# A change to a kernel

A Trainium2 kernel in Tile. Each change is traced through the code before it is run; then its result is given, and at the end why.

## The inputs

From the reference program:

~~~python
D_MODEL = 1024
BATCH = 1
SEQ = 1024
DEPTH = 1
ATT_HEADS = 8
HEAD_DIM = 64
D_ATT = ATT_HEADS * HEAD_DIM
Q_BLOCK = 128
ATT_SCALE = HEAD_DIM ** -0.5
FORGET_BIAS_MEAN = 2.0
D_CONV = 256
CONV_WIDTH = 31
POOL_WINDOWS = (2, 4, 8, 16)
N_POOL = len(POOL_WINDOWS)
POOL_GROUP = 64
D_POOL = N_POOL * POOL_GROUP
D_MIX = D_ATT + D_CONV + D_POOL
D_IN = 3 * D_ATT + ATT_HEADS + 2 * D_CONV + D_POOL
D_FF = 2816
FFN_CONV_WIDTH = 3
EPS = 1e-6
NEG = -1e30
kernel_name = 'hybrid_fox_conformer_pool_block'
_drawn_inputs = setup_inputs
def setup_inputs(seed: int = 0) -> dict:
    key = jax.random.key(seed)
    ks = jax.random.split(key, 20)
    f32 = jnp.float32
    L = DEPTH
    def nrm(k, shape, scale):
        return jax.random.normal(k, shape, f32) * scale
    return {
        'x': nrm(ks[0], (BATCH, SEQ, D_MODEL), 1.0),
        'norm1_g': 1.0 + nrm(ks[1], (L, D_MODEL), 0.02),
        'w_in': nrm(ks[2], (L, D_MODEL, D_IN), D_MODEL ** -0.5),
        'b_f': FORGET_BIAS_MEAN + nrm(ks[3], (L, ATT_HEADS), 0.5),
        'q_norm_g': 1.0 + nrm(ks[4], (L, HEAD_DIM), 0.02),
        'k_norm_g': 1.0 + nrm(ks[5], (L, HEAD_DIM), 0.02),
        'conv_dw_w': nrm(ks[6], (L, CONV_WIDTH, D_CONV), CONV_WIDTH ** -0.5),
        'conv_dw_b': nrm(ks[7], (L, D_CONV), 0.02),
        'conv_ln_g': 1.0 + nrm(ks[8], (L, D_CONV), 0.02),
        'conv_ln_b': nrm(ks[9], (L, D_CONV), 0.02),
        'conv_pw_w': nrm(ks[10], (L, D_CONV, D_CONV), D_CONV ** -0.5),
        'pool_w': nrm(ks[11], (L, N_POOL, POOL_GROUP, POOL_GROUP), POOL_GROUP ** -0.5),
        'pool_scale': 1.0 + nrm(ks[12], (L, D_POOL), 0.1),
        'w_out': nrm(ks[13], (L, D_MIX, D_MODEL), D_MIX ** -0.5),
        'norm2_g': 1.0 + nrm(ks[14], (L, D_MODEL), 0.02),
        'w_up': nrm(ks[15], (L, D_MODEL, 2 * D_FF), D_MODEL ** -0.5),
        'ffn_dw_w': nrm(ks[16], (L, FFN_CONV_WIDTH, 2 * D_FF), FFN_CONV_WIDTH ** -0.5),
        'w_down': nrm(ks[17], (L, D_FF, D_MODEL), D_FF ** -0.5),
    }
def setup_inputs(seed=0):
    import zlib
    import numpy as np
    out = dict(_drawn_inputs(seed))
    spreads = {}
    factors = {'norm1_g': 3.933,
     'q_norm_g': 8.0,
     'k_norm_g': 8.0,
     'conv_dw_b': 4.931,
     'conv_ln_g': 26.554,
     'conv_ln_b': 24.68,
     'norm2_g': 4.339}
    for name, (base, spread) in spreads.items():
        noise = np.random.default_rng([zlib.crc32(name.encode()), seed]).standard_normal(out[name].shape)
        drawn = base * np.exp(spread * noise) if base else spread * noise
        out[name] = __import__('jax').numpy.asarray(drawn.astype(out[name].dtype))
    for name, factor in factors.items():
        out[name] = (out[name] * factor).astype(out[name].dtype)
    return out
~~~

## The kernel

This version passes the check below.

~~~python
from contextlib import ExitStack
import concourse.bass as bass
import concourse.tile as tile
from concourse import mybir
from concourse.masks import make_identity
from concourse._compat import with_exitstack
F32 = mybir.dt.float32
F32R = mybir.dt.float32r
BF16 = mybir.dt.bfloat16
AF = mybir.ActivationFunctionType
ALU = mybir.AluOpType
AX = mybir.AxisListType
PSUM = bass.MemoryType.PSUM
P = 128
S = 1024
D = 1024
NT = S // P
KT = D // P
H = 8
DH = 64
D_IN = 2312
C_V, C_A, C_B, C_P = 1024, 1544, 1800, 2056
D_FF = 2816
NF = D_FF // P
CW = 31
PAD = CW - 1
EPS = 1e-6
BIG = 1e30
PC_G1, PC_CB, PC_LG, PC_LB, PC_PS = 0, 8, 10, 12, 14
PC_QG, PC_KG, PC_DW, PC_FW, PC_BF = 16, 17, 18, 80, 212
PC_N = 220
@with_exitstack
def tile_hybrid_block(ctx: ExitStack, tc: tile.TileContext, x: bass.AP, xT: bass.AP, prm: bass.AP,
                      g2: bass.AP, w_in: bass.AP, conv_pw: bass.AP, pool_w: bass.AP, w_out: bass.AP,
                      w_up: bass.AP, w_down: bass.AP, out: bass.AP):
    nc = tc.nc
    left = dict(side="left")
    right = dict(side="right")
    def split(dst_hi, dst_lo, src, lo=None):
        nc.scalar.copy(out=dst_hi, in_=src)
        (lo or nc.vector).tensor_tensor(out=dst_lo, in0=src, in1=dst_hi.bitcast(F32), op=ALU.subtract)
    def mm3(ps, a_hi, a_lo, b_hi, b_lo, first, last, more=False):
        nc.tensor.matmul(ps, a_hi, b_hi, start=first, stop=False, skip_group_check=more)
        nc.tensor.matmul(ps, a_hi, b_lo, start=False, stop=False, skip_group_check=more)
        nc.tensor.matmul(ps, a_lo, b_hi, start=False, stop=last, skip_group_check=more)
    const = ctx.enter_context(tc.tile_pool(name="const", bufs=1, **left))
    mxa = ctx.enter_context(tc.tile_pool(name="mxa", bufs=2, **left))
    s8 = ctx.enter_context(tc.tile_pool(name="s8", bufs=6, **right))
    par = const.tile([P, PC_N], F32, name="par")
    nc.sync.dma_start(out=par, in_=prm)
    def pc(col):
        return par[:, col:col + 1]
    ident = const.tile([P, P], F32, name="ident")
    make_identity(nc, ident)
    sel = const.tile([64, H], F32R, name="sel")
    nc.vector.tensor_tensor(out=sel, in0=ident[0:64, 0:8], in1=ident[0:64, 32:40], op=ALU.add)
    ident_b = const.tile([P, P], BF16, name="ident_b")
    nc.vector.tensor_copy(out=ident_b, in_=ident)
    mask_b = const.tile([P, P], BF16, name="mask_b")
    nc.gpsimd.memset(mask_b, 0.0)
    nc.gpsimd.affine_select(out=mask_b, in_=mask_b, pattern=[[-1, P]], compare_op=ALU.is_ge, fill=BIG, base=0,
                            channel_multiplier=1)
    nhalf = const.tile([P, H], F32, name="nhalf")
    nc.vector.memset(nhalf, -0.5)
    nqg = const.tile([P, 1], F32, name="nqg")
    nc.vector.tensor_scalar(out=nqg, in0=pc(PC_QG), scalar1=-(DH ** -0.5), scalar2=None, op0=ALU.mult)
    def rsqrt(dst, ss, n, cols):
        nc.gpsimd.tensor_scalar(out=dst, in0=ss, scalar1=1.0 / n, scalar2=EPS, op0=ALU.mult, op1=ALU.add)
        nc.gpsimd.tensor_tensor(out=dst, in0=dst, in1=nhalf[:, 0:cols], op=ALU.pow)
    cum_ctx = ExitStack()
    cumx = cum_ctx.enter_context(tc.tile_pool(name="cump", bufs=1, **right)).tile([64, S], F32R, name="cumx")
    rstd = const.tile([P, NT], F32, name="rstd")
    pa = ExitStack()
    hp = pa.enter_context(tc.tile_pool(name="hp", bufs=1, **left))
    wp = pa.enter_context(tc.tile_pool(name="wp", bufs=16, **left))
    tp_ = pa.enter_context(tc.tile_pool(name="tp_", bufs=3, **left))
    pa2 = ExitStack()
    rp = pa2.enter_context(tc.tile_pool(name="rp", bufs=5, **right))
    sp = pa2.enter_context(tc.tile_pool(name="sp", bufs=2, **right))
    psS_ctx = ExitStack()
    psS = psS_ctx.enter_context(tc.tile_pool(name="psS", bufs=2, space=PSUM))
    pmm = pa.enter_context(tc.tile_pool(name="pmm", bufs=4, space=PSUM))
    ptp = pa.enter_context(tc.tile_pool(name="ptp", bufs=2, space=PSUM))
    def raw(shape, name):
        t = rp.tile([P, 1056], F32, name=name, tag="raw")
        return t[0:shape[0], 0:shape[1]]
    def mmps():
        return pmm.tile([P, 512], F32, name="mm", tag="mm")
    def tpps():
        return ptp.tile([P, 512], F32, name="tp", tag="tp")
    hT = [[hp.tile([P, S], F32R, name=f"h{p}_{k}") for k in range(KT)] for p in "hl"]
    hhi, hlo = hT
    def load_xT(k):
        xr = raw((P, S), "xr")
        if k > 0:
            nc.sync.dma_start(out=xr, in_=xT[k * P:(k + 1) * P, :])
        for half in range(2):
            sl = slice(half * 512, half * 512 + 512)
            if k == 0:
                nc.sync.dma_start(out=xr[:, sl], in_=xT[0:P, sl])
            nc.scalar.activation(out=hhi[k][:, sl], in_=xr[:, sl], func=AF.Copy, scale=pc(PC_G1 + k))
            nc.vector.scalar_tensor_tensor(out=hlo[k][:, sl], in0=xr[:, sl], scalar=pc(PC_G1 + k),
                                           in1=hhi[k][:, sl].bitcast(F32), op0=ALU.mult, op1=ALU.subtract)
    wt = {}
    def load_w(k, c0, widths, lo=None):
        n = sum(widths)
        wr = raw((P, n), "wr")
        nc.sync.dma_start(out=wr, in_=w_in[k * P:(k + 1) * P, c0:c0 + n])
        o = 0
        for w in widths:
            t = wp.tile([P, 2, 264], F32R, name="w", tag="w")
            split(t[:, 0, 0:w], t[:, 1, 0:w], wr[:, o:o + w], lo)
            wt[(c0 + o, k)] = t
            o += w
    mcp = [mxa.tile([P, 4, 512], F32, name=f"mcp{g}", tag="mx") for g in range(2)]
    u = s8.tile([P, 2, 1056], F32, name="u", tag="s8")
    acc = s8.tile([P, 2, 1056], F32, name="acc", tag="s8")
    vv = [s8.tile([P, 2112], F32, name=f"v{i}", tag="s8")[:, 0:2048].rearrange("p (t c) -> p t c", t=NT)
          for i in range(2)]
    rb = s8.tile([P, 2112], F32, name="rb", tag="s8")[:, 0:S]
    put = s8.tile([P, 2, 1056], F32, name="pu", tag="s8")
    xst = [v.rearrange("p t c -> p (t c)")[:, a * D:(a + 1) * D] for v in vv for a in range(2)]
    pd = sp.tile([P, 2, 16], F32, name="pd", bufs=1)
    pw_hl = sp.tile([P, 2, 2, P], F32R, name="pw_hl", bufs=1)
    cw_hl = sp.tile([P, 2, 2, 256], F32R, name="cw_hl", bufs=1)
    fgt = sp.tile([P, NT, H], F32, name="fgt", bufs=1)
    nc.vector.memset(u[:, :, 0:PAD], 0.0)
    feats = [("b", 0), ("a", 0), ("b", 1), ("a", 1), ("p", 0), ("p", 1)]
    c_of = {"a": C_A, "b": C_B, "p": C_P}
    def feat_mm(ps, f, k, half):
        kind, i = f
        t = wt[(c_of[kind], k)]
        sl = slice(half * 512, half * 512 + 512)
        ws = slice(i * P, (i + 1) * P)
        mm3(ps, t[:, 0, ws], t[:, 1, ws], hhi[k][:, sl], hlo[k][:, sl], k == 0, k == KT - 1)
    def feat_evac(pss, f, half):
        kind, i = f
        sl = slice(half * 512, half * 512 + 512)
        if kind == "b":
            ub = u[:, i, PAD + half * 512:PAD + half * 512 + 512]
            nc.vector.tensor_tensor(out=ub, in0=pss, in1=rb[:, sl], op=ALU.mult)
            nc.scalar.activation(out=ub, in_=ub, func=AF.Sigmoid)
        if kind == "a":
            ua = u[:, i, PAD + half * 512:PAD + half * 512 + 512]
            ar = raw((P, 512), "ar")
            nc.vector.tensor_tensor(out=ar, in0=pss, in1=rb[:, sl], op=ALU.mult)
            nc.gpsimd.tensor_tensor(out=ua, in0=ar, in1=ua, op=ALU.mult)
        else:
            nc.vector.tensor_tensor(out=pu[i][:, 16 + half * 512:528 + half * 512], in0=pss, in1=rb[:, sl],
                                    op=ALU.mult)
    def x_stats(t):
        xt = xst[t % 4]
        nc.sync.dma_start(out=xt, in_=x[t * P:(t + 1) * P, :])
        nc.scalar.activation(out=xt, in_=xt, func=AF.Square, accum_out=ssq[:, t:t + 1])
    ones = sp.tile([P, P], F32, name="ones", bufs=1)
    nc.vector.memset(ones, 1.0)
    ssq = sp.tile([P, NT], F32, name="ssq", bufs=1)
    pu = []
    def row_bcast(half):
        ts = slice(half * 4, half * 4 + 4)
        rsqrt(rstd[:, ts], ssq[:, ts], D, 4)
        dg = acc[:, half, 0:512]
        for j in range(4):
            nc.vector.tensor_scalar(out=dg[:, j * P:(j + 1) * P], in0=ident,
                                    scalar1=rstd[:, half * 4 + j:half * 4 + j + 1], scalar2=None, op0=ALU.mult)
        ps = tpps()
        nc.tensor.matmul(ps, ones, dg, start=True, stop=True)
        nc.vector.tensor_copy(out=rb[:, half * 512:half * 512 + 512], in_=ps)
    def pool_work():
        pos = sp.tile([P, 16], F32, name="pos", bufs=1)
        nc.gpsimd.iota(pos, pattern=[[1, 16]], base=1, channel_multiplier=0,
                       allow_small_or_imprecise_dtypes=True)
        invw = sp.tile([P, 2], F32, name="invw", bufs=1)
        for g, w in enumerate((2, 4, 8, 16)):
            rows = slice((g % 2) * 64, (g % 2) * 64 + 64)
            nc.vector.tensor_scalar(out=pd[rows, g // 2, :], in0=pos[rows], scalar1=float(w), scalar2=None,
                                    op0=ALU.min)
            nc.vector.memset(invw[rows, g // 2:g // 2 + 1], 1.0 / w)
        nc.vector.reciprocal(out=pd, in_=pd)
        for i in range(2):
            cur = pu[i]
            for s in range(2 if i == 0 else 4):
                sh = 1 << s
                last = s == (1 if i == 0 else 3)
                nxt = raw((P, 1056), "pn")
                nc.vector.memset(nxt[:, 0:16], 0.0)
                rows = slice(64, P) if last else slice(0, P)
                nc.vector.tensor_tensor(out=nxt[rows, 16:16 + S], in0=cur[rows, 16:16 + S],
                                        in1=cur[rows, 16 - sh:16 - sh + S], op=ALU.add)
                if last:
                    nc.vector.tensor_copy(out=nxt[0:64, 16:16 + S], in_=cur[0:64, 16:16 + S])
                cur = nxt
                yield
            ui = pu[i][:, 16:16 + S]
            m16 = sp.tile([P, 16], F32, name="m16")
            nc.vector.tensor_tensor(out=m16, in0=cur[:, 16:32], in1=pd[:, i, :], op=ALU.mult)
            nc.vector.tensor_tensor(out=m16, in0=m16, in1=ui[:, 0:16], op=ALU.subtract)
            d = raw((P, S), "d")
            nc.vector.scalar_tensor_tensor(out=d, in0=cur[:, 16:16 + S], scalar=invw[:, i:i + 1], in1=ui,
                                           op0=ALU.mult, op1=ALU.subtract)
            nc.vector.tensor_copy(out=d[:, 0:16], in_=m16)
            yield
            for half in range(2):
                dhl = sp.tile([P, 2, 512], F32R, name="dhl", tag="shl")
                split(dhl[:, 0], dhl[:, 1], d[:, half * 512:half * 512 + 512])
                ps = tpps()
                mm3(ps, pw_hl[:, 0, i, :], pw_hl[:, 1, i, :], dhl[:, 0], dhl[:, 1], True, True)
                nc.vector.tensor_scalar(out=mcp[half][:, 2 + i, :], in0=ps, scalar1=pc(PC_PS + i), scalar2=None,
                                        op0=ALU.mult)
                yield
    def taps(c):
        for half in range(2):
            o = half * 512
            a = acc[:, c, o:o + 512]
            nc.vector.tensor_scalar(out=a, in0=u[:, c, o:o + 512], scalar1=pc(PC_DW + c * CW),
                                    scalar2=pc(PC_CB + c), op0=ALU.mult, op1=ALU.add)
            yield
            for j in range(1, CW):
                nc.vector.scalar_tensor_tensor(out=a, in0=u[:, c, o + j:o + j + 512],
                                               scalar=pc(PC_DW + c * CW + j), in1=a, op0=ALU.mult, op1=ALU.add)
                yield
    def conv_tail(half):
        o = half * 512
        yt = raw((P, S), "y").rearrange("p (t c) -> p t c", t=4)
        for t in range(4):
            ps = tpps()
            for c in range(2):
                nc.tensor.transpose(out=ps[:, c * P:(c + 1) * P], in_=acc[:, c, o + t * P:o + (t + 1) * P],
                                    identity=ident)
            st = sp.tile([P, 6], F32, name="st")
            nc.vector.bn_stats(out=st, in_=ps[:, 0:256])
            mv = sp.tile([P, 2], F32, name="mv")
            nc.vector.bn_aggr(out=mv, in_=st)
            rs = sp.tile([P, 1], F32, name="rs")
            rsqrt(rs, mv[:, 1:2], 1.0, 1)
            nc.vector.tensor_scalar(out=yt[:, t, :], in0=ps[:, 0:256], scalar1=mv[:, 0:1], scalar2=rs, op0=ALU.subtract,
                                    op1=ALU.mult)
            yield
        shl = []
        for c in range(2):
            ps = tpps()
            for t in range(4):
                nc.tensor.transpose(out=ps[:, t * P:(t + 1) * P], in_=yt[:, t, c * P:(c + 1) * P], identity=ident)
            sf = raw((P, 512), "sf")
            nc.scalar.activation(out=sf, in_=ps, func=AF.Silu, scale=pc(PC_LG + c), bias=pc(PC_LB + c))
            s_ = sp.tile([P, 2, 512], F32R, name="s_", tag="shl")
            split(s_[:, 0], s_[:, 1], sf)
            shl.append(s_)
            yield
        for n in range(2):
            ps = tpps()
            for c in range(2):
                mm3(ps, cw_hl[:, 0, c, n * P:(n + 1) * P], cw_hl[:, 1, c, n * P:(n + 1) * P],
                    shl[c][:, 0], shl[c][:, 1], c == 0, c == 1)
            nc.vector.tensor_copy(out=mcp[half][:, n, :], in_=ps)
            yield
    def side_work():
        yield from taps(0)
        yield from taps(1)
        yield from conv_tail(0)
        yield from conv_tail(1)
        yield from pool_work()
    bg = side_work()
    def step(n):
        for _ in range(n):
            next(bg, None)
    early, late = feats[:2], feats[2:]
    fps = {(f, half): mmps() if f[0] == "a" else psS.tile([P, 512], F32, name="s", tag="s")
           for f in early for half in range(2)}
    for k in range(KT):
        load_w(k, C_A, (256, 256))
        load_xT(k)
        for f in early:
            for half in range(2):
                feat_mm(fps[f, half], f, k, half)
    for t in range(NT):
        x_stats(t)
    for k in range(KT):
        load_w(k, C_P, (256,), nc.gpsimd)
    pu += [put[:, i, :] for i in range(2)]
    for i in range(2):
        nc.vector.memset(pu[i][:, 0:16], 0.0)
    for half in range(2):
        row_bcast(half)
    for f in early:
        for half in range(2):
            feat_evac(fps[f, half], f, half)
    for f in late:
        for half in range(2):
            ps = mmps()
            for k in range(KT):
                feat_mm(ps, f, k, half)
            feat_evac(ps, f, half)
            step(7)
    cwr = raw((P, 512), "cwr").rearrange("p (c n) -> p c n", c=2)
    nc.sync.dma_start(out=cwr, in_=conv_pw.rearrange("(c p) n -> p c n", p=P))
    split(cw_hl[:, 0], cw_hl[:, 1], cwr)
    pwr = raw((P, 256), "pwr").rearrange("p (c n) -> p c n", c=2)
    nc.vector.memset(pwr, 0.0)
    for g in range(4):
        ps_ = slice((g % 2) * 64, (g % 2) * 64 + 64)
        nc.sync.dma_start(out=pwr[ps_, g // 2, (g % 2) * 64:(g % 2) * 64 + 64], in_=pool_w[g])
    split(pw_hl[:, 0], pw_hl[:, 1], pwr)
    tok_chunks = [(C_V, 256), (C_V + 256, 264), (0, 256), (512, 256), (256, 256), (768, 256)]
    qk = {}
    def tok_mm(c0, w, t):
        ps = mmps()
        ts = slice(t * P, (t + 1) * P)
        for k in range(KT):
            w_ = wt[(c0, k)]
            mm3(ps[:, 0:w], hhi[k][:, ts], hlo[k][:, ts], w_[:, 0, 0:w], w_[:, 1, 0:w], k == 0, k == KT - 1)
        return ps
    def gate_cumsum():
        fz = sp.tile([P, NT * H], F32, name="fz", bufs=1)
        z = fgt.rearrange("p t h -> p (t h)")
        nc.vector.scalar_tensor_tensor(out=fz, in0=z, scalar=-1.0, in1=z, op0=ALU.mult, op1=ALU.max)
        nc.scalar.activation(out=fz, in_=fz, func=AF.Exp, scale=-1.0)
        nc.vector.tensor_scalar(out=fz, in0=fz, scalar1=1.0, scalar2=None, op0=ALU.add)
        nc.scalar.activation(out=fz, in_=fz, func=AF.Ln)
        nc.vector.scalar_tensor_tensor(out=fz, in0=z, scalar=0.0, in1=fz, op0=ALU.min, op1=ALU.subtract)
        lf = raw((H, S), "lf")
        for half in range(2):
            ps = tpps()
            for j in range(4):
                t = half * 4 + j
                nc.tensor.transpose(out=ps[0:H, j * P:(j + 1) * P], in_=fz[:, t * H:(t + 1) * H], identity=ident)
            nc.vector.tensor_copy(out=lf[:, half * 512:half * 512 + 512], in_=ps[0:H, :])
        cum = raw((H, S), "cum")
        nc.vector.tensor_tensor_scan(out=cum, data0=lf, data1=lf, initial=0.0, op0=ALU.add, op1=ALU.min)
        nc.vector.memset(cumx.bitcast(F32), 0.0)
        nc.vector.tensor_copy(out=cumx[0:H], in_=cum)
        nc.vector.tensor_tensor(out=cumx[32:32 + H], in0=cum, in1=cumx[0:H].bitcast(F32), op=ALU.subtract)
    qkT = {}
    qkp_ctx = ExitStack()
    rows = [slice(0, 64), slice(64, 128)]
    def prep_pair(pr, bank):
        ch, off = pr // 2, (pr % 2) * P
        tl = []
        for e in range(2):
            tl.append([qkp.tile([P, S], F32R, name=n, tag=n) for n in ("qT", "kh", "kl")])
            qkT[2 * pr + e] = tl[e]
        for src in range(2):
            for half in range(2):
                ps = bank()
                sl = slice(half * 512, half * 512 + 512)
                for j in range(4):
                    nc.tensor.transpose(out=ps[:, j * P:(j + 1) * P],
                                        in_=qk[src, ch][:, half * 4 + j, off:off + P], identity=ident)
                for e in range(2):
                    r, o = rows[e], rows[1 - e]
                    qT, kh, kl = tl[e]
                    hi, lo, gain = (qT, qT, nqg[r]) if src == 0 else (kh, kl, par[r, PC_KG:PC_KG + 1])
                    ro = o if src == 0 else r
                    nc.scalar.activation(out=hi[r, sl], in_=ps[r, :], func=AF.Copy, scale=gain)
                    nc.vector.scalar_tensor_tensor(out=lo[ro, sl], in0=ps[r, :], scalar=gain,
                                                   in1=hi[r, sl].bitcast(F32), op0=ALU.mult, op1=ALU.subtract)
                    if src == 1:
                        for t in (kh, kl):
                            nc.sync.dma_start(out=t[o, sl].bitcast(F32), in_=t[r, sl].bitcast(F32))
                yield
    for k in range(KT):
        load_w(k, C_V, (256, 264), nc.gpsimd)
    for ci, (c0, w) in enumerate(tok_chunks):
        if ci >= 2:
            dst = s8.tile([P, 2112], F32, name="qk", tag="s8")[:, 0:2048].rearrange("p (t c) -> p t c", t=NT)
            qk[ci % 2, (ci - 2) // 2] = dst
        if ci == 4:
            for _ in bg:
                pass
            pa2.close()
            qkp = qkp_ctx.enter_context(tc.tile_pool(name="qkp", bufs=3, **right))
            bg = prep_pair(0, tpps)
        for t in range(NT):
            ps = tok_mm(c0, w, t)
            if ci + 2 < len(tok_chunks):
                load_w(t, tok_chunks[ci + 2][0], (256,), nc.gpsimd)
            if ci < 2:
                nc.scalar.activation(out=vv[ci][:, t, :], in_=ps[:, 0:256], func=AF.Copy, scale=rstd[:, t:t + 1])
                if ci == 1:
                    nc.vector.scalar_tensor_tensor(out=fgt[:, t, :], in0=ps[:, 256:264],
                                                   scalar=rstd[:, t:t + 1],
                                                   in1=par[:, PC_BF:PC_BF + H], op0=ALU.mult, op1=ALU.add)
                step(3)
            else:
                sq = tp_.tile([P, DH], F32, name="sq")
                ss = tp_.tile([P, 4], F32, name="ss")
                for e in range(4):
                    nc.scalar.activation(out=sq, in_=ps[:, e * DH:(e + 1) * DH], func=AF.Square,
                                         scale=rstd[:, t:t + 1], accum_out=ss[:, e:e + 1])
                rsqrt(ss, ss, DH, 4)
                nc.gpsimd.tensor_scalar(out=ss, in0=ss, scalar1=rstd[:, t:t + 1], scalar2=None, op0=ALU.mult)
                nc.vector.tensor_tensor(out=dst[:, t, :].rearrange("p (h d) -> p h d", d=DH),
                                        in0=ps[:, 0:256].rearrange("p (h d) -> p h d", d=DH),
                                        in1=ss[:, :, None].broadcast_to([P, 4, DH]), op=ALU.mult)
                step(3 if ci < 4 else 1)
        if ci == 1:
            gate_cumsum()
    for _ in bg:
        pass
    pa.close()
    mxb = ctx.enter_context(tc.tile_pool(name="mxb", bufs=4, **left))
    matt = [mxb.tile([P, 4, 512], F32, name=f"matt{g}", tag="mx") for g in range(2)]
    pb = ExitStack()
    bp = pb.enter_context(tc.tile_pool(name="bp", bufs=2, **left))
    psT = pb.enter_context(tc.tile_pool(name="psT", bufs=3, space=PSUM))
    psX = pb.enter_context(tc.tile_pool(name="psX", bufs=1, space=PSUM))
    psF = pb.enter_context(tc.tile_pool(name="psF", bufs=2, space=PSUM))
    def xbank():
        return psX.tile([P, 512], F32, name="px", tag="px")
    def fbank():
        return psF.tile([P, 512], F32, name="f", tag="f")
    hd = {}
    def prep_head(h):
        vhl = bp.tile([P, NT, P], F32R, name="vhl")
        src = vv[h // 4][:, :, (h % 4) * DH:(h % 4) * DH + DH]
        split(vhl[:, :, 0:DH], vhl[:, :, DH:P], src, nc.gpsimd)
        ck = bp.tile([P, S], F32, name="ck")
        for half in range(2):
            ps = fbank()
            sl = slice(half * 512, half * 512 + 512)
            nc.tensor.matmul(ps, sel[:, h:h + 1].broadcast_to([64, P]), cumx[:, sl], start=True, stop=True)
            nc.scalar.copy(out=ck[:, sl], in_=ps)
        hd[h] = (vhl, ck)
    pr_t = {}
    def scores(h, g):
        qT, kh, kl = qkT[h]
        vhl, ck = hd[h]
        for i in (2 * g, 2 * g + 1):
            n = (i + 1) * P
            pt = bp.tile([P, 256 * (g + 1)], F32, name=f"p{g}", bufs=2)
            m = bp.tile([P, 2], F32, name="m", bufs=8)
            init = 3e38
            for c0 in range(0, n, 512):
                c1 = min(n, c0 + 512)
                ps = psS.tile([P, 512], F32, name="s", tag="s")
                for b, part in enumerate((kh, kl)):
                    nc.tensor.matmul(ps[:, 0:c1 - c0], qT[:, i * P:(i + 1) * P], part[:, c0:c1], start=b == 0,
                                     stop=b == 1 and c1 < n)
                if c1 == n:
                    nc.tensor.matmul(ps[:, n - P - c0:n - c0], ident_b, mask_b, start=False, stop=True)
                mc = m[:, c0 // 512:c0 // 512 + 1]
                nc.vector.tensor_tensor_reduce(out=pt[:, c0:c1], in0=ps[:, 0:c1 - c0], in1=ck[:, c0:c1], scale=1.0,
                                               scalar=init, op0=ALU.add, op1=ALU.min, accum_out=mc)
                init = mc
            l = bp.tile([P, 2], F32, name="l", bufs=8)
            nc.scalar.activation(out=pt[:, 0:n], in_=pt[:, 0:n], func=AF.Exp, scale=-1.0, bias=init,
                                 accum_out=l[:, 0:1])
            nc.vector.reciprocal(out=l[:, 1:2], in_=l[:, 0:1])
            nc.gpsimd.tensor_tensor(out=pt[:, 0:n], in0=pt[:, 0:n], in1=l[:, 1:2].broadcast_to([P, n]), op=ALU.mult)
            pr_t[h, i] = pt
    def values(h, g):
        vhl, ck = hd[h]
        p0, p1 = pr_t[h, 2 * g], pr_t[h, 2 * g + 1]
        po = xbank()
        for jj in range(g + 1):
            ps = psT.tile([P, 512], F32, name="t", tag="t")
            j0, j1 = 2 * jj, 2 * jj + 1
            srcs = [(p0, j0), (p1, j0), (p1, j1)] if jj == g else [(p0, j0), (p1, j0), (p0, j1), (p1, j1)]
            for a, (p, j) in enumerate(srcs):
                nc.tensor.transpose(out=ps[:, a * P:(a + 1) * P], in_=p[:, j * P:(j + 1) * P], identity=ident)
            n = len(srcs) * P
            pt = bp.tile([P, 2, 512], F32R, name="pt", bufs=4)
            split(pt[:, 0, 0:n], pt[:, 1, 0:n], ps[:, 0:n])
            c = 512 - n if jj == g else 0
            for b in range(2):
                if jj == 0 and b == 1:
                    pt0 = pt
                else:
                    nc.tensor.matmul(po[:, 0:256], vhl[:, j0, :], pt[:, b, 0:256], start=jj + b == 0, stop=False)
                nc.tensor.matmul(po[:, c:256], vhl[:, j1, :], pt[:, b, 256:n], start=False, stop=False)
        nc.tensor.matmul(po[:, 0:256], vhl[:, 0, :], pt0[:, 1, 0:256], start=False, stop=True)
        r = slice((h % 2) * 64, (h % 2) * 64 + 64)
        tmp = bp.tile([P, 256], F32, name="at")
        nc.scalar.copy(out=tmp[r, :], in_=po[64:128, 0:256])
        o = (g % 2) * 256
        nc.vector.tensor_tensor(out=matt[g // 2][r, h // 2, o:o + 256], in0=po[0:64, 0:256], in1=tmp[r, :], op=ALU.add)
    x2 = [None] * 4
    wo = {}
    def load_wo(half, k0, pool, bufs=2):
        sl = slice(half * 512, half * 512 + 512)
        for a in range(2):
            t = s8.tile([P, 2112], F32R, name="wo", tag="s8")[:, 0:2048].rearrange("p (k a n) -> p k a n", k=2, a=2)
            for b in range(2):
                k = k0 + 2 * a + b
                wr = pool.tile([P, 512], F32, name="wor", bufs=bufs)
                nc.sync.dma_start(out=wr, in_=w_out[k * P:(k + 1) * P, sl])
                split(t[:, b, 0], t[:, b, 1], wr, nc.gpsimd)
                wo[k, half] = t[:, b]
    def x2_slice(t, half):
        return x2[t // 2][:, (t % 2) * D + half * 512:(t % 2) * D + half * 512 + 512]
    def mix_mm(ps, m, half, k0):
        for n in range(4):
            w = wo[k0 + n, half]
            mm3(ps, m[:, 0, n, :], m[:, 1, n, :], w[:, 0], w[:, 1], n == 0, n == 3)
    def mix_out(g, half):
        for t in range(4 * g, 4 * g + 4):
            m = bp.tile([P, 2, 4, P], F32R, name="ms", bufs=1)
            o = (t % 4) * P
            split(m[:, 0], m[:, 1], mcp[g][:, :, o:o + P], nc.gpsimd)
            xr = bp.tile([P, 512], F32, name="wor")
            sl = slice(half * 512, half * 512 + 512)
            nc.sync.dma_start(out=xr, in_=x[t * P:(t + 1) * P, sl])
            ps = fbank()
            mix_mm(ps, m, half, 4)
            nc.vector.tensor_tensor(out=x2_slice(t, half), in0=ps, in1=xr, op=ALU.add)
            yield
    def mix_work():
        x2[0] = mxb.tile([P, 2048], F32, name="x2", tag="mx")
        x2[1] = mxb.tile([P, 2048], F32, name="x2", tag="mx")
        load_wo(0, 4, bp)
        yield from mix_out(0, 0)
        while not prep_done[0]:
            yield
        load_wo(1, 4, bp)
        yield from mix_out(0, 1)
        x2[2] = mxa.tile([P, 2048], F32, name="x2", tag="mx")
        x2[3] = s8.tile([P, 2112], F32, name="x2s", tag="s8")[:, 0:2048]
        yield from mix_out(1, 0)
        load_wo(0, 0, bp)
        yield from mix_out(1, 1)
    prep_done = [False]
    fill = mix_work()
    stages = [(h, g) for h in range(H) for g in (3, 0, 2, 1)]
    LOOK = 3
    prep_head(0)
    for st in stages[:LOOK]:
        scores(*st)
    pp = None
    for n, (h, g) in enumerate(stages):
        if n % 4 == 0 and h + 1 < H:
            prep_head(h + 1)
        if n + LOOK < len(stages):
            scores(*stages[n + LOOK])
        if n % 8 == 1 and h + 2 < H:
            pp = prep_pair(h // 2 + 1, fbank)
        if pp is not None:
            next(pp, None)
            prep_done[0] |= h == 5 and n % 8 == 7
        values(h, g)
        if n >= 4 and (n % 2 == 0 or prep_done[0]):
            next(fill, None)
    for _ in fill:
        pass
    pb.close()
    psS_ctx.close()
    qkp_ctx.close()
    cum_ctx.close()
    mlp = ExitStack()
    hp2 = mlp.enter_context(tc.tile_pool(name="hp2", bufs=8, **left))
    wx = mlp.enter_context(tc.tile_pool(name="wx", bufs=1, **left))
    ps_ctx = ExitStack()
    psE = ps_ctx.enter_context(tc.tile_pool(name="psE", bufs=1, space=PSUM))
    pcx = ExitStack()
    cp = pcx.enter_context(tc.tile_pool(name="cp", bufs=2, **left))
    psC = pcx.enter_context(tc.tile_pool(name="psC", bufs=2, space=PSUM))
    psD = pcx.enter_context(tc.tile_pool(name="psD", bufs=2, space=PSUM))
    x2d = tc.dram_tile([NT, P, D], F32, name="x2d")
    gd = tc.dram_tile([NF, P, S], F32, name="gd")
    def slot(pool, tag, name, dtype=F32):
        n = 2112 if tag == "s8" else 2048
        return pool.tile([P, n], dtype, name=name, tag=tag)[:, 0:2048].rearrange("p (q n) -> p q n", q=4)
    def hx(name, dtype=F32):
        return slot(hp2, "hx", name, dtype)
    hq = {q: hx(f"h{q}") for q in ("11", "21")}
    T = {q: (hx(f"t{q}h", F32R), hx(f"t{q}l", F32R)) for q in ("11", "21")}
    hq.update({q: hx(f"h{q}") for q in ("12", "22")})
    g2b = cp.tile([P, D], F32, name="g2b", bufs=1)
    nc.sync.dma_start(out=g2b, in_=g2)
    ms = {}
    def mix_att(t, half):
        g, o = t // 4, (t % 4) * P
        if half == 0:
            ms[t] = cp.tile([P, 2, 4, P], F32R, name="ms", bufs=3)
            split(ms[t][:, 0], ms[t][:, 1], matt[g][:, :, o:o + P])
        ps = psC.tile([P, 512], F32, name="c", tag="c")
        mix_mm(ps, ms[t], half, 0)
        xs = x2_slice(t, half)
        nc.vector.tensor_tensor(out=xs, in0=ps, in1=xs, op=ALU.add)
    raws, hl = {}, {}
    def load_up(f):
        raws[f] = slot(wx, "wx", "wur")
        nc.sync.dma_start(out=raws[f], in_=w_up[f].rearrange("p q k n -> p q (k n)"))
    def split_raw(f):
        hi = slot(mxb, "mx", "wuh", F32R)
        lo = slot(mxb, "mx", "wul", F32R)
        split(hi[:, 0:3], lo[:, 0:3], raws[f][:, 0:3])
        hl[f] = [(hi, lo)]
    SKEW = 2
    load_up(0)
    load_wo(1, 0, cp, 4)
    for t in range(SKEW):
        mix_att(t, 0)
    for t in range(NT):
        mix_att(t, 1)
        if t + SKEW < NT:
            mix_att(t + SKEW, 0)
        xh = cp.tile([P, D], F32, name="xh")
        xs = x2[t // 2][:, (t % 2) * D:(t % 2) * D + D]
        nc.gpsimd.dma_start(out=x2d[t], in_=xs)
        ss = cp.tile([P, 1], F32, name="ss2")
        nc.scalar.activation(out=xh, in_=xs, func=AF.Square, accum_out=ss)
        rsqrt(ss, ss, D, 1)
        nc.vector.scalar_tensor_tensor(out=xh, in0=xs, scalar=ss, in1=g2b, op0=ALU.mult, op1=ALU.mult)
        for q in range(2):
            ps = psD.tile([P, 512], F32, name="d", tag="d")
            for j in range(4):
                nc.tensor.transpose(out=ps[:, j * P:(j + 1) * P], in_=xh[:, (q * 4 + j) * P:(q * 4 + j + 1) * P],
                                    identity=ident)
            ts = slice((t % 4) * P, (t % 4) * P + P)
            pq = ps.rearrange("p (k n) -> p k n", k=4)
            quad = f"{q + 1}{t // 4 + 1}"
            if quad in T:
                hi, lo = T[quad]
                split(hi[:, :, ts], lo[:, :, ts], pq)
            nc.scalar.copy(out=hq[quad][:, :, ts], in_=pq)
        if t == 3:
            split_raw(0)
    pcx.close()
    ep = mlp.enter_context(tc.tile_pool(name="ep", bufs=4, **left))
    psO = ps_ctx.enter_context(tc.tile_pool(name="psO", bufs=1, space=PSUM))
    def ex(name, dtype=F32):
        return slot(ep, "ep", name, dtype)
    def sub(out, a, b):
        nc.vector.tensor_tensor(out=out, in0=a, in1=b, op=ALU.subtract)
    ws = {}
    def add_sums(f):
        r = raws[f]
        s = ws[f] = ex("ws")
        nc.vector.tensor_tensor(out=s[:, 0], in0=r[:, 3], in1=r[:, 2], op=ALU.add)
        sub(s[:, 1], s[:, 0], r[:, 0])
        sub(s[:, 2], r[:, 0], r[:, 3])
        sub(s[:, 3], r[:, 1], s[:, 1])
    def split_sums(f):
        hi, lo = ex("wsh", F32R), ex("wsl", F32R)
        split(hi, lo, ws[f])
        hl[f].append((hi, lo))
    def prod(ps, side, i, q, first, last):
        (hi, lo), (th, tl) = side, T[q]
        for k in range(4):
            ks = slice(k * P, k * P + P)
            mm3(ps, hi[:, i, ks], lo[:, i, ks], th[:, k], tl[:, k], first and k == 0, last and k == 3, True)
    def taps3(ac, us, e, f):
        w0 = PC_FW + (e * NF + f) * 3
        nc.scalar.activation(out=ac, in_=us, func=AF.Copy, scale=pc(w0 + 2))
        for j in (1, 2):
            nc.vector.scalar_tensor_tensor(out=ac[:, j:S], in0=us[:, 0:S - j], scalar=pc(w0 + 2 - j), in1=ac[:, j:S],
                                           op0=ALU.mult, op1=ALU.add)
    def make_T(q, src, pool, tag):
        hi, lo = slot(pool, tag, f"t{q}h", F32R), slot(pool, tag, f"t{q}l", F32R)
        split(hi, lo, src)
        T[q] = (hi, lo)
    def up(f):
        pool = (psE, psO)[f % 2]
        b1, b2, b3 = [pool.tile([P, 512], F32, name=n, tag=n) for n in ("b1", "b2", "b3")]
        raw_hl = hl[f][0]
        u = ex("u").rearrange("p (e h) n -> p e (h n)", e=2)
        ug, uv = u[:, 0], u[:, 1]
        h0, h1 = slice(0, 512), slice(512, 1024)
        prod(b1, raw_hl, 0, "11", True, True)
        nc.scalar.copy(out=ug[:, h0], in_=b1)
        prod(b2, raw_hl, 1, "21", True, True)
        nc.vector.tensor_tensor(out=ug[:, h0], in0=ug[:, h0], in1=b2, op=ALU.add)
        if f == 0:
            add_sums(0)
            split_sums(0)
            sub(hq["11"], hq["12"], hq["11"])
            make_T("1", hq["11"], s8, "s8")
            sub(hq["11"], hq["22"], hq["11"])
            make_T("2", hq["11"], s8, "s8")
            sub(hq["12"], hq["22"], hq["12"])
            make_T("3", hq["12"], s8, "s8")
            make_T("22", hq["22"], mxa, "mx")
            sub(hq["21"], hq["21"], hq["11"])
            make_T("4", hq["21"], hp2, "hx")
        sums = hl[f][1]
        prod(b1, sums, 1, "2", False, True)
        nc.scalar.copy(out=ug[:, h1], in_=b1)
        prod(b3, sums, 0, "1", True, True)
        nc.scalar.copy(out=uv[:, h1], in_=b3)
        if f + 1 < NF:
            load_up(f + 1)
            split_raw(f + 1)
            add_sums(f + 1)
        prod(b1, sums, 2, "3", False, True)
        nc.vector.tensor_tensor(out=uv[:, h1], in0=uv[:, h1], in1=b1, op=ALU.add)
        prod(b3, sums, 3, "22", False, True)
        nc.vector.tensor_tensor(out=ug[:, h1], in0=ug[:, h1], in1=b3, op=ALU.add)
        if f + 1 < NF:
            split_sums(f + 1)
        a = hx("ac").rearrange("p (e h) n -> p e (h n)", e=2)
        taps3(a[:, 0], ug, 0, f)
        nc.scalar.activation(out=a[:, 0], in_=a[:, 0], func=AF.Silu)
        prod(b1, raw_hl, 2, "4", False, True)
        nc.scalar.copy(out=uv[:, h0], in_=b1)
        taps3(a[:, 1], uv, 1, f)
        nc.gpsimd.tensor_tensor(out=a[:, 1], in0=a[:, 1], in1=a[:, 0], op=ALU.mult)
        nc.gpsimd.dma_start(out=gd[f], in_=a[:, 1])
    for f in range(NF):
        up(f)
    ps_ctx.close()
    NH = NF // 2
    psX = mlp.enter_context(tc.tile_pool(name="psX", bufs=1, space=PSUM, reuse_waits="tile"))
    X = [psX.tile([P, 512], F32, name=f"x{t}") for t in range(4)]
    Y = [psX.tile([P, 512], F32, name=f"y{t}") for t in range(4)]
    halves = (slice(0, 512), slice(512, 1024))
    def ga(dst, q, n):
        f = n + NH * (q[1] == "2")
        nc.sync.dma_start(out=dst, in_=gd[f][:, halves[q[0] == "2"]])
    def wb(dst, q, n):
        f = n + NH * (q[0] == "2")
        nc.sync.dma_start(out=dst, in_=w_down[f * P:(f + 1) * P, halves[q[1] == "2"]])
    def raw4(n):
        return slot(*((wx, "wx") if n % 3 == 0 else (ep, "ep")), "dr")
    def packed(per, count, names):
        got = []
        for n in range(count):
            if n % per == 0:
                pool, tag = next(names)
                cur = slot(pool, tag, "res")
            w = 4 // per
            got.append(cur[:, (n % per) * w:(n % per) * w + w])
        return got
    homes = iter([(s8, "s8")] * 6 + [(hp2, "hx")] * 8 + [(mxa, "mx")] * 2 + [(ep, "ep")] * 2)
    def load_acc(th, dh):
        t = slot(*next(homes), "acc")
        for j in range(4):
            nc.sync.dma_start(out=t[:, j], in_=x2d[th * 4 + j][:, halves[dh]])
        return t
    def add_to(acc, banks):
        for t in range(4):
            with tc.high_priority():
                nc.vector.tensor_tensor(out=acc[:, t], in0=acc[:, t], in1=banks[t], op=ALU.add)
    def store(acc, th, dh):
        for t in range(4):
            nc.gpsimd.dma_start(out=out[(th * 4 + t) * P:(th * 4 + t + 1) * P, halves[dh]], in_=acc[:, t])
    def step_mm(banks, h, i, first, last):
        hi, lo = h
        for t in range(4):
            ts = slice(t * P, t * P + P)
            mm3(banks[t], hi[:, i, ts], lo[:, i, ts], hi[:, i + 1], lo[:, i + 1], first, last, True)
    def hilo():
        return slot(mxb, "mx", "dh", F32R), slot(mxb, "mx", "dl", F32R)
    raw_t, st, ab, a11 = {}, [], [], []
    def load(p, n):
        r = raw_t[p, n] = slot(*raw_home[len(raw_t) % 3], "dr")
        if p == "a":
            ga(r[:, 0], "11", n)
            wb(r[:, 1], "11", n)
            ga(r[:, 2], "12", n)
            wb(r[:, 3], "21", n)
        elif p == "b":
            ga(r[:, 0], "22", n)
            ga(ab[n][:, 0], "21", n)
            wb(r[:, 1], "11", n)
            wb(ab[n][:, 1], "12", n)
            ga(a11[n][:, 0], "11", n)
            wb(r[:, 2], "22", n)
        elif p == "c":
            ga(r[:, 0], "12", n)
            wb(r[:, 1], "22", n)
        else:
            ga(r[:, 0], "22", n)
            wb(r[:, 1], "21", n)
    def prep(p, n):
        r = raw_t[p, n]
        if p == "b":
            nc.vector.tensor_tensor(out=r[:, 0], in0=r[:, 0], in1=ab[n][:, 0], op=ALU.add)
            sub(r[:, 1], ab[n][:, 1], r[:, 1])
            sub(st[n][:, 0], r[:, 0], a11[n][:, 0])
            sub(st[n][:, 1], r[:, 2], r[:, 1])
        elif p == "c":
            sub(r[:, 0], r[:, 0], st[n][:, 0])
            sub(ab[n][:, 0], a11[n][:, 0], ab[n][:, 0])
            sub(ab[n][:, 1], r[:, 1], ab[n][:, 1])
        elif p == "d":
            sub(r[:, 1], r[:, 1], st[n][:, 1])
        h = hilo()
        if p == "a":
            split(h[0], h[1], r)
        elif p == "d":
            split(h[0][:, 0:2], h[1][:, 0:2], r[:, 0:2])
        else:
            split(h[0][:, 0:2], h[1][:, 0:2], st[n] if p == "b" else ab[n])
            split(h[0][:, 2:4], h[1][:, 2:4], r[:, 0:2])
        return h
    raw_home = ((wx, "wx"), (ep, "ep"), (ep, "ep"))
    steps = [(p, n) for p in "abcd" for n in range(NH)]
    AHEAD, ready = 2, None
    for i in range(-AHEAD, len(steps)):
        if i == 0:
            st += packed(2, NH, homes)
            ab += packed(2, NH, homes)
            a11 += packed(4, NH, homes)
        if 0 <= i + AHEAD < len(steps):
            load(*steps[i + AHEAD])
        if 0 <= i + 1 < len(steps):
            ready = prep(*steps[i + 1])
        if i < 0:
            h = ready
            continue
        p, n = steps[i]
        if (p, n) == ("a", NH - 4):
            acc11 = load_acc(0, 0)
        if (p, n) == ("b", NH - 4):
            acc12 = load_acc(0, 1)
            acc22 = load_acc(1, 1)
        if (p, n) == ("d", 0):
            homes = iter([(s8, "s8")])
            acc21 = load_acc(1, 0)
        last = n == NH - 1
        step_mm(X, h, 0, (p, n) == ("a", 0), last)
        if p != "d":
            step_mm(Y, h, 2, n == 0 and p in "ab", last)
        h = ready
        if last:
            if p == "a":
                add_to(acc11, X)
                add_to(acc11, Y)
                store(acc11, 0, 0)
            elif p == "b":
                add_to(acc12, X)
                add_to(acc22, Y)
            elif p == "c":
                add_to(acc22, X)
                store(acc22, 1, 1)
                add_to(acc12, Y)
                store(acc12, 0, 1)
            else:
                add_to(acc21, X)
                store(acc21, 1, 0)
    mlp.close()
_INS = ["x", "xT", "prm", "g2", "w_in", "conv_pw", "pool_w", "w_out", "w_up", "w_down"]
_OUTS = [((1024, 1024), "float32")]
def _layout(i):
    import numpy as np
    def cols(a):
        return np.asarray(a).reshape(-1, P).T
    x = np.asarray(i["x"])[0]
    prm = np.concatenate([
        cols(i["norm1_g"][0]), cols(i["conv_dw_b"][0]), cols(i["conv_ln_g"][0]), cols(i["conv_ln_b"][0]),
        cols(i["pool_scale"][0]),
        cols(np.tile(np.asarray(i["q_norm_g"][0]), 2)), cols(np.tile(np.asarray(i["k_norm_g"][0]), 2)),
        np.asarray(i["conv_dw_w"][0]).reshape(CW, 2, P).transpose(2, 1, 0).reshape(P, 2 * CW),
        np.asarray(i["ffn_dw_w"][0]).reshape(3, 2 * NF, P).transpose(2, 1, 0).reshape(P, 6 * NF),
        np.tile(np.asarray(i["b_f"][0])[None], (P, 1)),
    ], axis=1)
    return {
        "x": x,
        "xT": x.T,
        "prm": prm,
        "g2": np.tile(np.asarray(i["norm2_g"][0])[None], (P, 1)),
        "w_in": np.asarray(i["w_in"])[0],
        "conv_pw": np.asarray(i["conv_pw_w"])[0],
        "pool_w": np.asarray(i["pool_w"])[0],
        "w_out": np.asarray(i["w_out"])[0],
        "w_up": np.asarray(i["w_up"])[0].reshape(2, 4, P, 2, NF, P)[
            np.array([0, 1, 1, 0]), :, :, np.array([0, 0, 1, 1])].transpose(3, 2, 0, 1, 4),
        "w_down": np.asarray(i["w_down"])[0],
    }
def kernel(**inputs):
    import numpy as _np
    import concourse.bacc as _bacc
    import concourse.tile as _tile
    from concourse import mybir as _mybir
    from concourse.bass_utils import run_bass_kernel_spmd as _run
    laid = _layout(inputs)
    nc = _bacc.Bacc("TRN2", target_bir_lowering=False, num_devices=1)
    arrays, args = {}, []
    for name in _INS:
        a = _np.ascontiguousarray(laid[name])
        arrays[f"in_{name}_dram"] = a
        args.append(nc.dram_tensor(f"in_{name}_dram", a.shape, _mybir.dt.from_np(a.dtype), kind="ExternalInput").ap())
    for i, (shape, dtype) in enumerate(_OUTS):
        dt = _mybir.dt.from_np(_np.dtype(dtype))
        args.append(nc.dram_tensor(f"out_{i}_dram", shape, dt, kind="ExternalOutput").ap())
    with _tile.TileContext(nc, schedule_with_timeline_sim=True) as tc:
        tile_hybrid_block(tc, *args)
    r = _run(nc, [arrays], core_ids=[0])
    got = tuple(r.results[0][f"out_{i}_dram"] for i in range(len(_OUTS)))
    return got[0].reshape(1, S, D)
~~~

## The check

Each version is built for the chip and then run in the instruction-level simulator with its race detector on. The run must end, and the outputs must be finite and agree with the reference within bounds. A version can fail by a data race, a semaphore race, a deadlock, NaN or inf, wrong values, a read of memory that it has not written, or a refusal by the build. The simulator fills memory that was never written with NaN and refuses most reads of bytes that still belong to an earlier tile. Tile gives a tile its slot at its first write; tiles of one tag take their slots in the order in which the code first writes them, while other ready work may be reordered; a deadlock over slots is found when the kernel is built.

## Change 1, to the kernel above

~~~diff
--- before.py
+++ after.py
@@ -563,7 +563,10 @@
         return slot(hp2, "hx", name, dtype)
     hq = {q: hx(f"h{q}") for q in ("11", "21")}
     T = {q: (hx(f"t{q}h", F32R), hx(f"t{q}l", F32R)) for q in ("11", "21")}
-    hq.update({q: hx(f"h{q}") for q in ("12", "22")})
+    hq.update({q: hx(f"h{q}") for q in ("2", "3")})
+    T["22"] = (slot(s8, "s8", "t22h", F32R), slot(mxa, "mx", "t22l", F32R))
+    def sub(out, a, b):
+        nc.vector.tensor_tensor(out=out, in0=a, in1=b, op=ALU.subtract)
     g2b = cp.tile([P, D], F32, name="g2b", bufs=1)
     nc.sync.dma_start(out=g2b, in_=g2)
     ms = {}
@@ -601,18 +604,28 @@
         nc.scalar.activation(out=xh, in_=xs, func=AF.Square, accum_out=ss)
         rsqrt(ss, ss, D, 1)
         nc.vector.scalar_tensor_tensor(out=xh, in0=xs, scalar=ss, in1=g2b, op0=ALU.mult, op1=ALU.mult)
+        ts = slice((t % 4) * P, (t % 4) * P + P)
+        pq = []
         for q in range(2):
             ps = psD.tile([P, 512], F32, name="d", tag="d")
             for j in range(4):
                 nc.tensor.transpose(out=ps[:, j * P:(j + 1) * P], in_=xh[:, (q * 4 + j) * P:(q * 4 + j + 1) * P],
                                     identity=ident)
-            ts = slice((t % 4) * P, (t % 4) * P + P)
-            pq = ps.rearrange("p (k n) -> p k n", k=4)
-            quad = f"{q + 1}{t // 4 + 1}"
-            if quad in T:
+            pq.append(ps.rearrange("p (k n) -> p k n", k=4))
+        if t < 4:
+            for q, quad in enumerate(("11", "21")):
                 hi, lo = T[quad]
-                split(hi[:, :, ts], lo[:, :, ts], pq)
-            nc.scalar.copy(out=hq[quad][:, :, ts], in_=pq)
+                split(hi[:, :, ts], lo[:, :, ts], pq[q])
+                nc.scalar.copy(out=hq[quad][:, :, ts], in_=pq[q])
+        else:
+            t1, t2, t3, t4 = [hq[q][:, :, ts] for q in ("11", "2", "3", "21")]
+            nc.scalar.copy(out=t3, in_=pq[0])
+            sub(t1, pq[0], t1)
+            hi, lo = T["22"]
+            split(hi[:, :, ts], lo[:, :, ts], pq[1])
+            sub(t2, pq[1], t1)
+            sub(t3, pq[1], t3)
+            sub(t4, t4, t2)
         if t == 3:
             split_raw(0)
     pcx.close()
@@ -620,8 +633,6 @@
     psO = ps_ctx.enter_context(tc.tile_pool(name="psO", bufs=1, space=PSUM))
     def ex(name, dtype=F32):
         return slot(ep, "ep", name, dtype)
-    def sub(out, a, b):
-        nc.vector.tensor_tensor(out=out, in0=a, in1=b, op=ALU.subtract)
     ws = {}
     def add_sums(f):
         r = raws[f]
@@ -645,8 +656,8 @@
         for j in (1, 2):
             nc.vector.scalar_tensor_tensor(out=ac[:, j:S], in0=us[:, 0:S - j], scalar=pc(w0 + 2 - j), in1=ac[:, j:S],
                                            op0=ALU.mult, op1=ALU.add)
-    def make_T(q, src, pool, tag):
-        hi, lo = slot(pool, tag, f"t{q}h", F32R), slot(pool, tag, f"t{q}l", F32R)
+    def make_T(q, src, *homes_):
+        hi, lo = [slot(*home, f"t{q}{n}", F32R) for home, n in zip(homes_, "hl")]
         split(hi, lo, src)
         T[q] = (hi, lo)
     def up(f):
@@ -663,15 +674,10 @@
         if f == 0:
             add_sums(0)
             split_sums(0)
-            sub(hq["11"], hq["12"], hq["11"])
-            make_T("1", hq["11"], s8, "s8")
-            sub(hq["11"], hq["22"], hq["11"])
-            make_T("2", hq["11"], s8, "s8")
-            sub(hq["12"], hq["22"], hq["12"])
-            make_T("3", hq["12"], s8, "s8")
-            make_T("22", hq["22"], mxa, "mx")
-            sub(hq["21"], hq["21"], hq["11"])
-            make_T("4", hq["21"], hp2, "hx")
+            make_T("2", hq["2"], (s8, "s8"), (s8, "s8"))
+            make_T("1", hq["11"], (s8, "s8"), (s8, "s8"))
+            make_T("3", hq["3"], (s8, "s8"), (mxa, "mx"))
+            make_T("4", hq["21"], (hp2, "hx"), (hp2, "hx"))
         sums = hl[f][1]
         prod(b1, sums, 1, "2", False, True)
         nc.scalar.copy(out=ug[:, h1], in_=b1)
@@ -786,6 +792,7 @@
     raw_home = ((wx, "wx"), (ep, "ep"), (ep, "ep"))
     steps = [(p, n) for p in "abcd" for n in range(NH)]
     AHEAD, ready = 2, None
+    order = ctx.enter_context(tc.manual_schedule(engines={mybir.EngineType.SP}))
     for i in range(-AHEAD, len(steps)):
         if i == 0:
             st += packed(2, NH, homes)
~~~

### Trace

1. Hunks in order.
 - Hunk 1: `hq` gets "2" and "3" in place of "12" and "22" (hp2, tag hx). `T["22"]` becomes one s8 tile plus one mxa tile. `sub` moves up.
 - Hunk 2: the token loop keeps both psD banks in a list `pq`. For t<4 it splits and copies as before. For t>=4 it forms the four differences.
 - Hunk 3: the old `sub` is removed.
 - Hunk 4: `make_T` takes two homes.
 - Hunk 5: the five subs and five make_T calls of `up(0)` become four make_T calls. "3" lands in s8+mxa.
 - Hunk 6: `tc.manual_schedule(engines={SP})` is entered on `ctx` before the down-projection loop.

2. Names. `sub` is now defined before the token loop, its first user, and `add_sums`, `up` and `prep` see the same function. `slot` stands above `hx`, so the `T["22"]` line can call it. A search for `hq["12"]` and `hq["22"]` finds only removed lines. In `make_T`, `slot(*home, f"t{q}{n}", F32R)` fills pool, tag, name and dtype in order. `zip(homes_, "hl")` pairs two homes with h and l. `prod` reads T keys "11", "21", "2", "1", "3", "22" and "4", all of which are defined.

3. Values. The old code had A=h11, B=h12, C=h21, E=h22, with the first digit the feature half and the second the token half. It gave T1=B-A, T2=E-T1, T3=E-B and T4=C-T2.
 - Trip t=0: ts=0:128. `pq[0]` goes to T11 and hq11, and `pq[1]` to T21 and hq21.
 - Trip t=4: ts=0:128 again, where hq11 holds token block 0. `nc.scalar.copy(out=t3, in_=pq[0])` puts B in t3. `sub(t1, pq[0], t1)` gives B-A, and `sub(t2, pq[1], t1)` gives E-(B-A). `sub(t3, pq[1], t3)` gives E-B, and `sub(t4, t4, t2)` gives C-T2.
 - Trip t=7: ts=384:512, paired with token block 3.
 All 512 columns are covered. The operands and the order of subtraction match the old ones, so rounding is the same too.

4. Is any in-place sub reading too late? t1 is read by `sub(t2, ...)` after its rewrite, as intended. t3 and t4 read their own elements only, at identical addresses. T11 and T21 are separate tiles, so overwriting hq11 and hq21 spoils no product operand. Tile orders each read-after-write by tile access, the Scalar copy to t3 before the Vector sub included.

5. Operand rules. Each new sub has at most one PSUM input: `pq[0]` or `pq[1]` with an SBUF tile. `sub(t4, t4, t2)` is SBUF only. The Trainium skill's PSUM page forbids two PSUM tensor inputs on VectorE, and none occurs. Shapes are [128,4,128] on both sides. All SBUF operands start at partition 0, so the cross-quadrant warning does not apply. Outputs are F32 or F32R in SBUF.

6. PSUM. psE has 3 banks, psC 2 and psD 2, making 7. In one trip both psD tiles are alive, and bufs=2 holds them. On t+1 the first psD tile waits for the last reader of `pq[0]`, which is `sub(t1, ...)` or the t3 copy. Neither needs anything of t+1. Scalar and Vector both touch the bank of `pq[1]` (the copy in `split`, then the subs), and the Trainium skill says such pairs collide if they overlap. Tile's same-bank tracking serializes them within a tensor.

7. Does T22h find an s8 slot at t=4? The six s8 slots at that time are counted as follows.
 - vv[0] and vv[1] are last read by prep_head(3) and prep_head(7), so they are released.
 - The qk tiles are gone after pair 3.
 - wo(0,4) ends with mix_out(1,0), and wo(1,4) ends with mix_out(1,1).
 - The live ones are x2[3], two tiles of wo(0,0) and two of wo(1,0), five in all.
 The sixth slot goes to T22h. Although tile() for T22h is called before `load_wo(1, 0, cp, 4)`, slots follow first writes, and T22h is first written at t=4, after those loads.

8. mxa has bufs=2. mcp[0]'s slot went to x2[2], and mcp[1] is last read in mix_out(1,1). T22l takes that slot at t=4. T3l needs x2[2]'s slot. x2[2] covers t=4 and 5, and its last readers are the x2d DMA and the scalar_tensor_tensor of t=5, well before `up(0)`. No cycle.

9. s8 in `up(0)`: T2h, T2l, T1h, T1l and T3h are five tiles beside T22h, six in all. The slots needed are those of wo(0,0), wo(1,0) and x2[3], whose last readers are in trip t=7. They are already written in program order.

10. hx: 2 hq, 4 T, "2" and "3" make 8 of 8. `make_T("4", ...)` wants two more. Who frees them? T11 is last read by `prod(b1, raw_hl, 0, "11", ...)`, but `up(1)` also reads "11".

11. Correction on step 10: T11 and T21 are read by every `up(f)`, so they stay. The free slots come from hq. hq2 is released after make_T("2"), hq11 after make_T("1") and hq3 after make_T("3"). That gives three before make_T("4"), which needs two while hq21 is still its source. T11, T21 and T4 then hold 6, leaving 2 slots for "ac". The old code had hq11, hq12 and hq22 free at that point, also three.

12. Down phase homes. s8 gives 6, hx 8, mxa 2, ep 2, total 18. Use is st 6, ab 6, a11 3 and acc 3, total 18. All T tiles are last read in `up(21)`. Swapping which T sits in mxa changes nothing after that.

13. manual_schedule on SP. Its definition is not printed, and the Trainium skill does not say. By its name it keeps SP's instructions in written order. Would that order block? Every SP DMA from here is a `load` or `load_acc`.
 - i=-2: load(0) in wx. i=-1: load(1) in ep, then prep(0). i=0: load(2), prep(1). i=1: load(3) in wx, whose slot prep(0) freed earlier.
 - i=7: acc11 goes to mxa's second home, which a T tile held last.
 - i=18: load(20) in ep, prep(19), then acc12 and acc22 in ep. Only raw 20 is live, so 3 of 4 ep slots are free.
 - i=33: load(35), prep(34)=(d,1), then acc21 in s8. It needs a packed st tile back. st[0] and st[1] share one, last read by prep(33) and prep(34), both written before it.
 Thus every slot wait points backwards in the code. Loads of `gd` and `x2d` wait on Pool-queue DMAs written earlier. No SP instruction waits on a later one, so an in-order queue progresses.

14. Exit order. `ctx` closes the manual context first, then mxb, s8, mxa and const. `mlp.close()` runs inside it and writes no SP instruction in the printed code. `order` is unused afterwards. Whether the builder objects to pools closing inside it cannot be seen. `tc.high_priority()` in add_to covers only Vector adds.

15. Weighing. The arithmetic is the same, the slot counts close at exactly 6, 2 and 8, and no read precedes its writer. The riskiest new access is T22h's first write at t=4 into the full s8 pool. It is closed by the count of five live tiles, vv[1] having been released at prep_head(7). The remaining doubt is the unprinted manual_schedule, where a deadlock or build refusal would come from. The forecast is a pass.

Verdict before the run: it passes the check (chance of passing: 84 in 100).

### Result

The version passed the check.

## Why change 1 passed

A near version deadlocked:

~~~text
DeadlockException: Deadlock detected!
Tile t3l_5947 (needed by I-5949, InstTensorTensor from kernel.py::41) is waiting for a slot of tag 's8' of pool 's8' (bufs=6); all of that tag's slots are held by t1h_5942, t1l_5943, t22h_5426, t2h_5938, t2l_5939, t3h_5946.
Tile wsh_6017 (needed by I-6019, InstTensorCopy from kernel.py::40) is waiting for a slot of tag 'ep' of pool 'ep' (bufs=4); all of that tag's slots are held by u_5902, ws_5986, wsh_5934, wsl_5935.
Tile wur_6220 (needed by I-6221, InstDMACopy from kernel.py::585) is waiting for a slot of tag 'wx' of pool 'wx' (bufs=1); all of that tag's slots are held by wur_6100.
[cut]
~~~

From that version to this one:

~~~diff
--- before.py
+++ after.py
@@ -657,6 +657,6 @@
             nc.vector.scalar_tensor_tensor(out=ac[:, j:S], in0=us[:, 0:S - j], scalar=pc(w0 + 2 - j), in1=ac[:, j:S],
                                            op0=ALU.mult, op1=ALU.add)
-    def make_T(q, src, pool, tag):
-        hi, lo = slot(pool, tag, f"t{q}h", F32R), slot(pool, tag, f"t{q}l", F32R)
+    def make_T(q, src, *homes_):
+        hi, lo = [slot(*home, f"t{q}{n}", F32R) for home, n in zip(homes_, "hl")]
         split(hi, lo, src)
         T[q] = (hi, lo)
@@ -675,8 +675,8 @@
             add_sums(0)
             split_sums(0)
-            make_T("2", hq["2"], s8, "s8")
-            make_T("1", hq["11"], s8, "s8")
-            make_T("3", hq["3"], s8, "s8")
-            make_T("4", hq["21"], hp2, "hx")
+            make_T("2", hq["2"], (s8, "s8"), (s8, "s8"))
+            make_T("1", hq["11"], (s8, "s8"), (s8, "s8"))
+            make_T("3", hq["3"], (s8, "s8"), (mxa, "mx"))
+            make_T("4", hq["21"], (hp2, "hx"), (hp2, "hx"))
         sums = hl[f][1]
         prod(b1, sums, 1, "2", False, True)
~~~

The easiest place to break was the s8 count in `up(0)`. `T["22"]` now takes its high half from s8 during the token loop. `make_T("2", ...)` and `make_T("1", ...)` take four more s8 slots and `make_T("3", ...)` a fifth, filling `bufs=6`. The low half of T3 would be a seventh tile.

`make_T("3", hq["3"], (s8, "s8"), (mxa, "mx"))` sends it to mxa. That pool has two slots. `t22l` takes the one that mcp[1] left, and `t3l` takes the one of x2[2], last read in trip t=5. The other five s8 slots come back from x2[3], two tiles of `load_wo(0, 0, bp)` and two of `load_wo(1, 0, cp, 4)`.

The near version put both halves of T3 in s8. Its message lists exactly t1h, t1l, t22h, t2h, t2l and t3h as holders while `t3l_5947` waits. Every `up(f)` reads these operands, so none is released before the last one, and the products of `up(0)` with "3" need `t3l` first. The stalled `wsh_6017` and `wur_6220` likely follow from that.

The rule is that a tile's slot returns only after its last access, read or write. It comes from the language's slot handling and from the message. The near version gives no program, so nothing of it reaches a chip. This version on a chip: not run.

The trace in hindsight. Steps 8 and 9 decided it: six s8 tiles, with T3l in mxa beside T22l.

False details:
- Step 1, "The five subs": the removed lines of `up(0)` hold four subs and five make_T calls.
- Step 9, "whose last readers are in trip t=7": wo(0,0) is last read by `mix_att(t + SKEW, 0)` at t=5. Those of wo(1,0) and x2[3] are in t=7.
- Step 15, "into the full s8 pool": step 7 counts five live tiles, so one slot is free at t=4.

None changes the outcome. Step 13 rested on a guess from the name `manual_schedule`. The result settles that the build accepts it and finds no deadlock, and that pools may close inside it. It does not show what the call orders.

To carry over. When an operand that lives through a whole loop moves into a shared tag, count every long-lived tile of that tag against `bufs`, both the high and the low half, at the last first write before the loop's readers.
